# A change to a kernel

A Trainium2 kernel in raw Bass. Each change is traced through the code before it is run; then its result is given, and at the end why.

## The inputs

From the reference program:

~~~python
D_MODEL = 1024
BATCH = 1
SEQ = 512
DEPTH = 1
CHUNK = 64
HEAD_DIM = 64
N_Q_HEADS = 16
N_KV_HEADS = 2
Q_GROUP = N_Q_HEADS // N_KV_HEADS
WINDOW = 128
N_PREV_CHUNKS = WINDOW // CHUNK - 1
ROPE_THETA = 10000.0
D_ATTN_Q = N_Q_HEADS * HEAD_DIM
D_ATTN_KV = N_KV_HEADS * HEAD_DIM
D_RNN = 1280
N_RNN_BLOCKS = 16
RNN_BLOCK = D_RNN // N_RNN_BLOCKS
CONV_WIDTH = 4
RG_C = 8.0
D_IN = D_ATTN_Q + 2 * D_ATTN_KV + 2 * D_RNN
N_EXPERTS = 32
TOP_K = 4
D_EXPERT = 1024
SWIGLU_LIMIT = 7.0
SWIGLU_ALPHA = 1.702
MOE_BLOCK = 128
NORM_EPS = 1e-6
N_MOD = 6
kernel_name = "hybrid_swa_rglru_moe_block"
~~~

The reference program's inputs, by name, type and shape:

~~~text
x: float32 [1, 512, 1024]
c: float32 [1, 1024]
positions: int32 [1, 512]
w_ada: float32 [1, 1024, 6144]
b_ada: float32 [1, 6144]
g_pre_mix: float32 [1, 1024]
g_post_mix: float32 [1, 1024]
g_pre_ffn: float32 [1, 1024]
g_post_ffn: float32 [1, 1024]
w_in: float32 [1, 1024, 3840]
sinks: float32 [1, 16]
conv_w: float32 [1, 4, 1280]
conv_b: float32 [1, 1280]
w_rg_a: float32 [1, 16, 80, 80]
b_rg_a: float32 [1, 16, 80]
w_rg_x: float32 [1, 16, 80, 80]
b_rg_x: float32 [1, 16, 80]
rg_lambda: float32 [1, 1280]
w_branch_attn: float32 [1, 1024, 1024]
w_branch_rnn: float32 [1, 1280, 1024]
w_merge_gate: float32 [1, 1024, 2048]
b_merge_gate: float32 [1, 2048]
w_out: float32 [1, 1024, 1024]
w_router: float32 [1, 1024, 32]
b_router: float32 [1, 32]
w_e1: float32 [1, 32, 1024, 2048]
b_e1: float32 [1, 32, 2048]
w_e2: float32 [1, 32, 1024, 1024]
b_e2: float32 [1, 32, 1024]
~~~

## The kernel

This version passes the check below. Parts that the changes do not touch are left out, as marked.

~~~python
from contextlib import ExitStack
import concourse.bass as bass
from concourse import mybir
ALU = mybir.AluOpType
ACT = mybir.ActivationFunctionType
F32 = mybir.dt.float32
F32R = mybir.dt.float32r
BF16 = mybir.dt.bfloat16
I32 = mybir.dt.int32
U32 = mybir.dt.uint32
AX_X = mybir.AxisListType.X
P = 128
KB = 1024
SEQ, D = 512, 1024
KT = D // P
TT = SEQ // P
CHUNK, HD, NQ, NKV = 64, 64, 16, 2
NC = SEQ // CHUNK
D_RNN, RB, NRB = 1280, 80, 16
MT = D_RNN // P
CONV = 4
NE, TOPK, DE = 32, 4, 1024
LIMIT, ALPHA = 7.0, 1.702
SIG_LIMIT = 0.9999933068838914
# ... lines 25 to 27 left out
N_FIRST = NE - 1
N_LAST = N_BLOCKS - N_FIRST
# ... lines 30 to 35 left out
MS = 12
HS = 4
R_CONVW, R_BMG, R_GPM, R_C, R_CONVB, R_BA, R_BX, R_LAM, R_END = 0, 40, 56, 64, 72, 82, 92, 102, 112
# ... lines 39 to 41 left out
PAIRS = [(k, m) for m in range(MT) for k in gate_pairs(m)]
READY = [[m for m in range(MT) if max(gate_pairs(m)) // 2 == j] for j in range(MT // 2)]
HALF_PAIRS = len(PAIRS) // 2
def gate_pieces():
    out = []
    for q, (k, m) in enumerate(PAIRS[:HALF_PAIRS]):
        for b in range(NRB // 2):
            r0, r1 = max(b * RB, k * P), min((b + 1) * RB, (k + 1) * P)
            c0, c1 = max(b * RB, m * P), min((b + 1) * RB, (m + 1) * P)
# ... lines 51 to 76 left out
WEIGHTS = [n for n, it in enumerate(STREAM) if it[0] != "ada"]
ADAS = [n for n, it in enumerate(STREAM) if it[0] == "ada"]
W_MIX = len(WEIGHTS)
W_RNN, W_BR, W_KV, W_Q, W_MG, W_BA, W_OUT = 0, 10, 22, 23, 27, 31, 35
assert W_OUT + 4 == W_MIX and (W_MIX + 1) % HS == 0
BR_GATE = [WEIGHTS.index(STREAM.index(("mg", D + W * p))) for p in range(4)]
BR_PROJ = [WEIGHTS.index(STREAM.index(("br", p, 0))) for p in range(4)]
# ... lines 84 to 89 left out
class Steps:
    def __init__(self, eng, sem):
        self.eng, self.sem, self.n, self.at = eng, sem, 0, None
    def __call__(self, ins):
        ins.then_inc(self.sem, 1)
        self.n += 1
        return ins
    def wait(self, back=0):
        n = self.n - back
        self.eng.wait_ge(self.sem, n if self.at is None else self.at + n)
    def link(self, ins):
        self(ins)
        self.wait()
def hybrid_block(nc, a, out):
    with ExitStack() as ctx:
        def sem(name):
            return ctx.enter_context(nc.semaphore(name))
# ... lines 107 to 118 left out
        ident = keep("ident", [P, P])
        ones = keep("ones", [P, P])
        iota_f = keep("iota_f", [P, P])
        before = keep("before", [P, P])
# ... lines 123 to 126 left out
        modc = keep("modc", [P, 2, KT])
        small = keep("small", [P, 64])
# ... lines 129 to 132 left out
        topw = keep("topw", [P, TT, TOPK])
        ssq = keep("ssq", [P, 4, TT])
# ... lines 135 to 145 left out
        def z(name, shape, dt, kb):
            return put(name, shape, dt, zone + int(kb * KB))
# ... lines 148 to 151 left out
        hT = [z(f"hT{i}", [P, KT, SEQ], F32R, 16 * i) for i in range(2)]
# ... lines 153 to 155 left out
        xt = z("xt", [P, TT, D], F32, 88)
        rows = z("rows", [P, P], F32, 104)
        htmp = z("htmp", [P, 2, SEQ], F32, 106)
        xjunk = z("xjunk", [P, D], F32, 110)
        acc = [z("acc0", [P, 2 * D], F32, 114), z("acc1", [P, 2 * D], F32, 114), z("acc2", [P, 2 * D], F32, 92)]
        gw = z("gw", [P, 2, len(PAIRS), P], F32, 88)
# ... lines 162 to 183 left out
        hfT = z("hfT", [P, KT, P], F32, 88)
# ... lines 185 to 188 left out
        wr = z("wr", [P, KT, NE], F32, 114)
        brt = z("brt", [P, NE], F32, 115)
        bt16 = z("bt16", [NE, 3 * DE], BF16, 88)
# ... lines 192 to 194 left out
        pick = z("pick", [P, 2, TOPK * TT], F32, 104.75)
        over_f = z("over_f", [P, N_LAST + 2], F32, 105)
        ohe = z("ohe", [P, 2, TOPK * TT, NE], F32, 118)
        oh_slot = z("oh_slot", [P, TOPK * TT, P], F32, 64)
        oh_blk = z("oh_blk", [P, TOPK * TT, 64], F32, 72)
        tabf = z("tabf", [P, 2, 64], F32, 76)
        route = z("route", [P, 40, NE], F32, 98)
        xg = z("xg", [P, D], F32, 64)
        xT = [z(f"xT{i}", [P, KT, P], F32R, 68 + 4 * i) for i in range(2)]
        sg, gmin, ucl = (z(n, [P, 512], F32, 76 + 2 * i) for i, n in enumerate(("sg", "gmin", "ucl")))
        act_h = z("act_h", [P, 2, 512], F32, 82)
        aT = [z(f"aT{i}", [P, KT, P], F32R, 86 + 4 * i) for i in range(2)]
# ... lines 207 to 216 stand in the diff
        yk_d = nc.dram_tensor("yk_d", (SEQ * TOPK, D), F32).ap()
        chunk_in = [sem(f"chunk_in{i}") for i in range(MS)]
        hi_done = sem("hi_done")
        split_done = sem("split_done")
        chunk_used = sem("chunk_used")
        ada_used = sem("ada_used")
        small_in = sem("small_in")
        rows_in = sem("rows_in")
# ... lines 225 to 228 left out
        gw_zero = sem("gw_zero")
# ... lines 230 to 242 left out
        tr_done = sem("tr_done")
        htmp_done = sem("htmp_done")
        hT_hi = sem("hT_hi")
        hT_done = sem("hT_done")
# ... lines 247 to 299 left out
        x2_out = sem("x2_out")
        h2_tr = sem("h2_tr")
        hfT_done = sem("hfT_done")
        lg_ps = sem("lg_ps")
# ... lines 304 to 312 left out
        tab_done = sem("tab_done")
# ... lines 314 to 319 left out
        glu_step = sem("glu_step")
        sg_done = sem("sg_done")
# ... lines 322 to 324 left out
        aT_done = sem("aT_done")
        y_done = sem("y_done")
        y_out = sem("y_out")
# ... lines 328 to 340 stand in the diff
        x_tok = a["x"][0].rearrange("(i p) d -> p i d", p=P)
        def chunk_src(it):
            if it[0] == "ada":
# ... lines 344 to 350 left out
            if it[0] == "br":
                h = MT // 2
                return w_br[it[2] * h * P:(it[2] + 1) * h * P, it[1] * W:(it[1] + 1) * W].rearrange("(k p) n -> p k n", p=P), h
            return w_out[it[1] * 2 * P:(it[1] + 1) * 2 * P, :].rearrange("(k p) n -> p k n", p=P), 2
        def tile_ready(eng, first, t, w):
            if t % 2 == 0:
                eng.wait_ge(first, t // 2 + 1)
            else:
                eng.wait_ge(chunk_used, w + 1)
# ... lines 360 to 365 left out
        def words(it):
            return (MT // 2) * W if it[0] == "br" else CH
# ... lines 368 to 370 left out
        mix_uses = [len([n for n in range(len(STREAM)) if n % RS == i]) if i < RS else 0 for i in range(MS)]
        def slot_free(eng, n):
            if STREAM[n][0] == "ada":
                eng.wait_ge(ada_used, ADAS.index(n) + 1)
            else:
                eng.wait_ge(chunk_used, WEIGHTS.index(n) + 1)
        def expert_src(e, i):
            if i < 8:
                half, what, kk = i // 4, (i // 2) % 2, i % 2
                c0 = what * DE + half * 512
                return w_e1[0, e, kk * 512:(kk + 1) * 512, c0:c0 + 512].rearrange("o (k p) n -> p (o k) n", p=P)
            r0 = (i - 8) * 256
            return w_e2[0, e, r0:r0 + 256, :].rearrange("o (k p) n -> p (o k) n", p=P)
# ... lines 384 to 390 stand in the diff
                              a[("w_rg_a", "w_rg_x")[which]][0, b::NRB // 2, r0 - b * RB:r1 - b * RB, c0 - b * RB:c1 - b * RB]
                              .rearrange("b p n -> p b n")).then_inc(gw_in, 16)
# ... lines 393 to 398 stand in the diff
                src, k = chunk_src(it)
                dst = raw[n % RS][:, 0:words(it)]
                if k is not None:
                    dst = dst.rearrange("p (k n) -> p k n", k=k)
                sp.dma_start(dst, src).then_inc(chunk_in[n % RS], 16)
                if n == KT + RS - 1:
                    load_gate_weights(sp, 0)
            sp.wait_ge(chunk_used, W_BA)
            for i in list(range(RS, 8)) + list(range(RS)) + list(range(8, MS)):
                if i < RS:
                    slot_free(sp, last_use[i])
# ... lines 410 to 422 stand in the diff
                    e = sp.value_load(over_i[0:1, bass.DynSlice(t, 1)], min_val=0, max_val=NE - 1)
# ... lines 424 to 443 stand in the diff
            g = nc.gpsimd
            g.memset(ident[:, :], 0.0).then_inc(consts, 1)
            g.memset(ones[:, :], 1.0).then_inc(consts, 1)
# ... lines 447 to 453 left out
            g.affine_select(out=ident[:, :], in_=ident[:, :], compare_op=ALU.not_equal, fill=1.0, base=0,
                            pattern=[[-1, P]], channel_multiplier=1).then_inc(consts, 1)
            g.iota(asgv[:, :, :], pattern=[[1, TOPK], [P * TOPK, TT]], base=1, channel_multiplier=TOPK,
# ... lines 457 to 464 stand in the diff
            pool.wait_ge(acc_zero, 2)
            pool.dma_start(acc[1][0:1, :], a["b_ada"][0:1, CH:2 * CH]).then_inc(acc_in[1], 16)
            pool.wait_ge(gates_ps, MT)
# ... lines 468 to 474 left out
            pool.wait_ge(tab_done, 1)
# ... lines 476 to 478 left out
            g.memset(small[:, 60:61], 0.0).then_inc(ysb_free, 1)
            pool.wait_ge(xg_zero, 1)
            def gather(at):
                g.tensor_copy(idx_now[:, 0:1], tok_i[:, at:at + 1]).then_inc(idx_done, 1)
# ... lines 483 to 486 left out
            def scatter_dma():
                pool.indirect_dma_start(out=yk_d[:, :], out_offset=bass.IndirectOffsetOnAxis(
                    ap=idx_now[:, 1:2].bitcast(U32), axis=0), in_=ysb[:, :], in_offset=None,
                                        bounds_check=SEQ * TOPK - 1, oob_is_err=False).then_inc(y_out, 16)
# ... lines 491 to 495 left out
            def iteration(b):
# ... lines 497 to 507 left out
                pool.wait_ge(y_out, b * 16 + 16)
                tick(2).then_inc(ysb_free, 1)
            with pool.Fori(0, N_FIRST) as b:
                iteration(b)
            n_last = pool.value_load(over_i[0:1, N_LAST + 1:N_LAST + 2], min_val=1, max_val=N_LAST)
# ... lines 513 to 519 stand in the diff
            s = nc.scalar
            act.dma_start(rows[R_C:R_C + KT, :], a["c"].rearrange("o (r c) -> (o r) c", c=P)).then_inc(rows_in, 16)
# ... lines 522 to 530 stand in the diff
            sk = a["sinks"].rearrange("o (t h) -> h o t", h=2)
            for h in range(2):
                act.dma_start(sink[64 * h:64 * h + 64, :], sk[h].to_broadcast([64, 8]), allow_slow_non_contiguous=True).then_inc(small_in, 16)
            act.dma_start(freq[:, :], a["inv_freq"][:, :]).then_inc(small_in, 16)
            act.wait_ge(cols_done, 1)
            s.activation(small[:, 0:8], cols[:, R_C:R_C + 8], ACT.Exp, scale=-1.0).then_inc(cexp, 1)
            act.wait_ge(x_in, 16)
            for i in range(TT):
                if i:
                    act.wait_ge(ssq_done, i)
                s.activation(xjunk[:, :], xt[:, i, :], ACT.Square, accum_out=ssq[:, 0, i:i + 1]).then_inc(ssq_done, 1)
# ... lines 542 to 550 stand in the diff
                n = WEIGHTS[w]
                c = words(STREAM[n])
                act.wait_ge(chunk_in[n % RS], 16 * (n // RS + 1))
                if w >= HS:
# ... lines 555 to 560 stand in the diff
            load_gate_weights(act, 1)
            act.wait_ge(sp_done, 1)
            def conv_rows(j):
                for m in (2 * j, 2 * j + 1):
# ... lines 565 to 567 left out
                    s.activation(xrp[:, CONV - 1:CONV - 1 + SEQ], ps[:, m % 2, :], ACT.Copy).then_inc(xrp_done, 1)
            def gelu_square(m):
# ... lines 570 to 572 left out
                s.activation(g2[:, m % 2, :], ps[:, 4 + m % 4, :], ACT.Square).then_inc(g2_done, 1)
# ... lines 574 to 577 left out
            for j in range(MT // 2):
                if 2 * j + 2 < MT:
                    conv_rows(j + 1)
                for m in READY[j]:
# ... lines 582 to 590 left out
                    s.activation(th_a[:, :], dec[:, :], ACT.Square).then_inc(a_done, 1)
# ... lines 592 to 600 left out
                    s.activation(rnnT[0][:, m, :], g2[:, m % 2, :], ACT.Copy).then_inc(rnn_hi, 1)
                    if m == READY[j][-1] and j < MT // 2 - 1 or m == MT - 2:
                        round_hi(2 * j + 5)
            act.wait_ge(rnn_lo, MT)
            act.dma_start(scale_f[:, :], a["g_pre_ffn"].to_broadcast([P, D])).then_inc(gpost_in, 16)
# ... lines 606 to 627 left out
            for g_ in range(NKV):
                for h in range(2):
                    s.activation(kT[64 * h:64 * h + 64, g_, :], rot[64 * g_:64 * g_ + 64, 0, :], ACT.Copy).then_inc(kT_done, 1)
            round_hi(W_Q + 1)
            act.wait_ge(chunk_used, W_KV + 1)
            for twice in range(2):
                for bank, b0, nb in ((1, 0, 4), (2, 4, 3)):
                    s.activation(vb[:, b0:b0 + nb, :, twice, :],
                                 ps[:, bank, 0:nb * P].rearrange("p (b g d) -> p b g d", g=NKV, d=HD), ACT.Copy).then_inc(v_done, 1)
# ... lines 637 to 646 left out
            for step_ in range(NU + 3):
                u = step_
                if u < NU:
# ... lines 650 to 654 left out
                    for jj in range(4):
                        s.activation(prob[:, u % 2, jj, 0:n], ps[:, u % 2, jj * P:jj * P + n], ACT.Exp,
                                     bias=small[:, o + jj:o + jj + 1], scale=HD ** -0.5,
                                     accum_out=small[:, 16 + o + jj:17 + o + jj])
                    s.activation(small[:, 32 + o:36 + o], small[:, 4 + o:8 + o], ACT.Exp).then_inc(e_done, 1)
                u = step_ - 2
                if 0 <= u < NU:
# ... lines 662 to 665 left out
                    s.activation(probT[0:n, u % 2, :, :], ps[0:n, 2 + u % 2, :].rearrange("p (j n) -> p j n", n=P), ACT.Copy).then_inc(pT_done, 1)
                u = step_ - 3
                if u >= 0:
                    g_, c = u // NC, u % NC
                    act.wait_ge(o_ps, u + 1)
                    for h in range(2):
                        s.activation(attn[64 * h:64 * h + 64, 4 * g_:4 * g_ + 4, c, 0, :],
                                     ps[64 * h:64 * h + 64, 4 + u % 2, :].rearrange("p (j h q) -> p j h q", h=2, q=CHUNK)[:, :, h, :],
                                     ACT.Copy).then_inc(o_hi, 1)
# ... lines 675 to 683 left out
            for t in range(KT):
                act.wait_ge(mrg_sum, t + 1)
                s.activation(mrgT[0][:, t, :], mtmp[:, t % 2, :], ACT.Copy, scale=0.5).then_inc(mrg_hi, 1)
# ... lines 687 to 693 left out
            act.dma_start(wr[:, :, :], a["w_router"][0].rearrange("(k p) n -> p k n", p=P)).then_inc(bt_in, 16)
            act.dma_start(brt[:, :], a["b_router"].to_broadcast([P, NE])).then_inc(bt_in, 16)
            act.wait_ge(bpart_done, 1)
            act.wait_ge(chunk_used, W_MIX)
            squares = [0]
            def square_sum(src, dst):
                if squares[0]:
                    act.wait_ge(e_ssq, squares[0])
                s.activation(junk[:, :] if len(src.shape) == 2 else junk[:, :].rearrange("p (b n) -> p b n", b=2),
                             src, ACT.Square, accum_out=dst).then_inc(e_ssq, 1)
                squares[0] += 1
                act.wait_ge(e_ssq, squares[0])
            def post_norm(i):
                square_sum(ps[:, 2 * i:2 * i + 2, :], ssq[:, 0, i:i + 1])
                s.activation(ssq[:, 1, i:i + 1], ssq[:, 0, i:i + 1], ACT.Sqrt, bias=eps[:, 0:1], scale=1.0 / D).then_inc(e_rms, 1)
            def pre_norm(i):
                act.wait_ge(x2_done, i + 1)
                square_sum(x2[:, i, :], ssq[:, 2, i:i + 1])
                s.activation(ssq[:, 3, i:i + 1], ssq[:, 2, i:i + 1], ACT.Sqrt, bias=eps[:, 0:1], scale=1.0 / D).then_inc(n_rms, 1)
            def h2_columns(i):
# ... lines 714 to 716 left out
                if i:
                    act.wait_ge(lg_ps, i)
                s.activation(hfT[:, :, :], ps[:, 2 * i:2 * i + 2, :].rearrange("p b (k n) -> p (b k) n", n=P), ACT.Copy).then_inc(hfT_done, 1)
            post_norm(0)
            post_norm(1)
            for i in range(TT):
# ... lines 723 to 725 left out
                if i == TT - 1:
                    act.dma_start(x2_d.rearrange("(i p) d -> p i d", p=P), x2[:, :, :]).then_inc(x2_out, 16)
# ... lines 728 to 731 left out
            for i in range(TT):
                s.activation(topw[:, i, :], topw[:, i, :], ACT.Exp, accum_out=ssq[:, 0, i:i + 1]).then_inc(wexp, 1)
            def hi_x(b, half):
                act.wait_ge(xT_ps, b * 2 + (half + 1))
                s.activation(xT[0][:, 4 * half:4 * half + 4, :], ps[:, 6 + half, :].rearrange("p (k n) -> p k n", n=P), ACT.Copy).then_inc(xT_hi, 1)
            def hi_w(b, i):
                act.wait_ge(chunk_in[i], b * 16 + 16 * (mix_uses[i] + 1))
                act.wait_ge(chunk_used, b * MS + (W_MIX + i - HS + 1))
                s.activation(hi[i % HS][:, :], raw[i][:, :], ACT.Copy).then_inc(hi_done, 1)
            def sigmoid(b, half):
                act.wait_ge(chunk_used, b * MS + (W_MIX + 4 * half + 2))
                if half:
                    act.wait_ge(glu_done, b * 2 + 1)
                s.activation(sg[:, :], ps[:, 2 * half, :], ACT.Sigmoid, scale=ALPHA).then_inc(sg_done, 1)
            def hi_a(b, half):
                act.wait_ge(aT_ps, b * 2 + (half + 1))
                s.activation(aT[0][:, 4 * half:4 * half + 4, :], ps[:, 6 + half, :].rearrange("p (k n) -> p k n", n=P), ACT.Copy).then_inc(aT_hi, 1)
            def iteration(b, more):
                for i in range(3, MS):
# ... lines 751 to 759 stand in the diff
                hi_x(b + 1, 1)
                def next_three():
                    for i in range(3):
# ... lines 763 to 765 left out
                act.wait_ge(chunk_used, b * MS + (W_MIX + MS))
                s.activation(ysb[:, :].rearrange("p (h n) -> p h n", h=2), ps[:, 4:6, :], ACT.Copy).then_inc(y_done, 1)
            s.activation(small[:, 61:62], eps[:, :], ACT.Copy).then_inc(y_done, 1)
# ... lines 769 to 772 left out
            with act.Fori(0, N_FIRST) as b:
                iteration(b, lambda f: f())
            n_last = act.value_load(over_i[0:1, N_LAST + 1:N_LAST + 2], min_val=1, max_val=N_LAST)
            with act.Fori(0, N_LAST) as t:
                with act.If(n_last > t):
                    def if_more(f):
                        with act.If(n_last > t + 1):
                            f()
# ... lines 781 to 787 stand in the diff
        def _(dve):
            v = nc.vector
            step = Steps(dve, dve_step)
# ... lines 791 to 794 left out
            def advance(w):
                while w < W_MIX and done_items[0] <= WEIGHTS[w]:
                    n = done_items[0]
                    done_items[0] += 1
                    it, r = STREAM[n], raw[n % RS]
                    if it[0] == "ada":
                        q = ADAS.index(n)
                        part, k = it[1], it[2]
                        dve.wait_ge(chunk_in[n % RS], 16 * (n // RS + 1))
                        if k == 0:
                            dve.wait_ge(acc_in[part], 16)
                        else:
                            dve.wait_ge(ada_used, q)
                        v.scalar_tensor_tensor(out=acc[part][:, :], in0=r[:, :], scalar=scol[:, k:k + 1],
                                               in1=acc[part][:, :], op0=ALU.mult, op1=ALU.add).then_inc(ada_used, 1)
                    else:
                        ww = WEIGHTS.index(n)
                        c = words(it)
                        dve.wait_ge(hi_done, ww + 1)
                        v.tensor_tensor(lo[n % RS][:, 0:c], r[:, 0:c], hi[hi_slot(ww)][:, 0:c].bitcast(F32),
                                        ALU.subtract).then_inc(split_done, 1)
# ... lines 816 to 821 left out
            v.tensor_tensor(scol[:, :], cols[:, R_C:R_C + 8], small[:, 0:8], ALU.mult).then_inc(scol_done, 1)
            link(v.tensor_scalar(small[:, 30:40], cols[:, R_LAM:R_LAM + MT], -1.0, None, ALU.mult))
            v.tensor_tensor(small[:, 10:20], small[:, 30:40], cols[:, R_LAM:R_LAM + MT], ALU.max).then_inc(sp_exp, 1)
            link(v.tensor_scalar(small[:, 30:40], small[:, 30:40], 0.0, None, ALU.max))
            v.tensor_scalar(bcol[:, 0:16], cols[:, R_BMG:R_BMG + 16], 0.5, None, ALU.mult)
            v.tensor_scalar(bcol[:, 16:26], cols[:, R_BA:R_BA + MT], 0.5, None, ALU.mult)
            link(v.tensor_scalar(bcol[:, 26:36], cols[:, R_BX:R_BX + MT], 0.5, None, ALU.mult))
            dve.wait_ge(scol_done, 1)
            while STREAM[done_items[0]][0] == "ada":
# ... lines 831 to 833 left out
                if k == KT // 2:
                    dve.wait_ge(rms_done, 1)
                    link(v.reciprocal(ssq[:, 1, :], ssq[:, 1, :]))
                    for i in range(TT):
                        v.tensor_scalar(xt[:, i, :], xt[:, i, :], ssq[:, 1, i:i + 1], None, ALU.mult).then_inc(xn_done, 1)
                dve.wait_ge(chunk_in[n % RS], 16 * (n // RS + 1))
                if k == 0:
                    dve.wait_ge(acc_in[0], 16)
                else:
# ... lines 843 to 848 stand in the diff
            v.tensor_tensor(modc[:, 1, :], modc[:, 1, :], cols[:, R_GPM:R_GPM + KT], ALU.mult).then_inc(mod_done, 1)
            dve.wait_ge(mod_done, 1)
            for k in range(KT + 1):
                if k < KT:
                    dve.wait_ge(tr_done, k + 1)
# ... lines 854 to 860 stand in the diff
                    dve.wait_ge(hT_hi, k)
                    ins = v.tensor_tensor(hT[1][:, k - 1, :], htmp[:, (k - 1) % 2, :], hT[0][:, k - 1, :].bitcast(F32), ALU.subtract)
# ... lines 863 to 869 stand in the diff
                for t in range(1, CONV):
                    ins = v.scalar_tensor_tensor(out=x_, in0=xrp[:, t:t + SEQ], scalar=w_[t], in1=x_, op0=ALU.mult, op1=ALU.add)
                    if t < CONV - 1:
                        link(ins)
                ins.then_inc(conv_done, 1)
            advance(1)
            dve.wait_ge(cexp, 2)
            e_, z_, z2_, p_ = small[:, 20:30], small[:, 40:50], small[:, 50:60], small[:, 10:20]
# ... lines 878 to 928 left out
            for q in range(8):
                dve.wait_ge(mod_ps, 2 + q)
                h = slice(512 * (q % 2), 512 * (q % 2) + 512)
                if q < 2:
                    ins = v.tensor_tensor(gate_m[:, h], gate_m[:, h], ps[:, q, :], ALU.mult)
                elif q < 4:
                    ins = v.tensor_copy(shift_f[:, h], ps[:, q, :])
                elif q < 6:
                    ins = v.scalar_tensor_tensor(out=scale_f[:, h], in0=ps[:, q, :], scalar=1.0, in1=scale_f[:, h], op0=ALU.add, op1=ALU.mult)
                else:
                    ins = v.tensor_tensor(gate_f[:, h], gate_f[:, h], ps[:, q, :], ALU.mult)
                ins.then_inc(mod_done, 1)
# ... lines 941 to 960 left out
            for h in range(2):
                ins = v.tensor_scalar(sin[64 * h:64 * h + 32, :], sin[64 * h:64 * h + 32, :], -1.0, None, ALU.mult)
# ... lines 963 to 971 left out
            def rotate_q(t):
# ... lines 973 to 982 left out
                for h in range(2):
                    hs = slice(64 * h, 64 * h + 64)
                    ins = v.tensor_tensor(qbd[hs, t, :, h, :], rot[hs, r, :].rearrange("p (c q) -> p c q", q=CHUNK),
# ... lines 986 to 991 left out
            for step_ in range(NU + 3):
# ... lines 993 to 1020 left out
                if u >= 0:
                    g_, c = u // NC, u % NC
                    dve.wait_ge(o_hi, 2 * u + 2)
                    for h in range(2):
                        hs = slice(64 * h, 64 * h + 64)
                        ins = v.tensor_tensor(attn[hs, 4 * g_:4 * g_ + 4, c, 1, :],
# ... lines 1027 to 1058 left out
            v.tensor_copy(sel[:, :], onehot[:, 0:1].to_broadcast([3 * NE, P])).then_inc(sel_done, 1)
            v.memset(over_f[:, :], float(NE - 1)).then_inc(bpart_done, 1)
# ... lines 1061 to 1082 left out
            def choose(i):
                dve.wait_ge(lg_ps, i + 1)
# ... lines 1085 to 1097 left out
            for k in range(TOPK):
                for i in range(TT):
                    ins = v.tensor_scalar(oh[:, TT * k + i, :], iota_e, idxf[:, i, k:k + 1], None, ALU.is_equal)
# ... lines 1101 to 1104 left out
            for i in range(TT):
                ins = v.tensor_scalar(topw[:, i, :], top8[:, i, 0:TOPK], top8[:, i, 0:1], None, ALU.subtract)
            ins.then_inc(wsub, 1)
# ... lines 1108 to 1123 left out
            for t, val in ((0, blk), (1, q0)):
                for k in range(TOPK):
                    ins = v.tensor_tensor(prod[:, TT * k:TT * k + TT, :], oh[:, TT * k:TT * k + TT, :], val, ALU.mult)
                link(ins)
                link(v.tensor_reduce(pick[:, t, :], prod, AX_X, ALU.add))
            dve.wait_ge(x2_out, 16)
# ... lines 1130 to 1133 left out
            for o in range(N_OVER):
                ins = v.tensor_scalar(route[:, 24 + o, :], incl, float(o), None, ALU.is_le)
# ... lines 1136 to 1142 left out
            link(v.tensor_tensor(topw[:, :, :], topw[:, :, :], ssq[:, 0, :].unsqueeze(2).to_broadcast([P, TT, TOPK]), ALU.mult))
# ... lines 1144 to 1148 left out
            v.tensor_scalar(tok_i[:, :], asg_i[:, :], 2, None, ALU.arith_shift_right).then_inc(tab_done, 1)
            def lo_w(b, i):
                dve.wait_ge(hi_done, b * MS + (W_MIX + i + 1))
# ... lines 1152 to 1155 left out
                v.tensor_tensor(xT[1][:, h, :], ps[:, 6 + half, :].rearrange("p (k n) -> p k n", n=P),
                                xT[0][:, h, :].bitcast(F32), ALU.subtract).then_inc(xT_done, 1)
            def lo_a(b, half):
                dve.wait_ge(aT_hi, b * 2 + (half + 1))
# ... lines 1160 to 1187 stand in the diff
                lo_x(b + 1, 1)
                def next_three():
                    for i in range(3):
# ... lines 1191 to 1196 left out
            with dve.Fori(0, N_FIRST) as b:
                iteration(b, lambda: b + 1, lambda f: f())
            n_last = dve.value_load(over_i[0:1, N_LAST + 1:N_LAST + 2], min_val=1, max_val=N_LAST)
            with dve.Fori(0, N_LAST) as t:
                with dve.If(n_last > t):
                    def if_more(f):
                        with dve.If(n_last > t + 1):
# ... lines 1204 to 1224 stand in the diff
            PARTS = ((0, 0), (0, 1), (1, 0))
            def chunk(w):
                pe.wait_ge(split_done, w + 1)
# ... lines 1228 to 1235 stand in the diff
                                  start=start and k == 0 and q == 0, stop=stop and k == kn - 1 and q == 2)
                return last
            pe.wait_ge(consts, 7)
            pe.wait_ge(rows_in, 16 * 8)
            nc.tensor.transpose(ps[:, 7, 0:R_END], rows[0:R_END, :], ident[0:R_END, 0:R_END]).then_inc(cols_ps, 1)
            pe.wait_ge(xn_done, TT)
            for k in range(KT):
# ... lines 1243 to 1262 stand in the diff
                for m in (2 * j, 2 * j + 1):
                    if m >= 4:
                        pe.wait_ge(gelu_done, m - 3)
                    last = feature_major(4 + m % 4, parts, (m % 2) * P, hT, 0, KT, True, True)
                    last.then_inc(chunk_used if m % 2 else g_ps, 1)
            def branch_gate(p):
                parts = chunk(BR_GATE[p])
                for t in (2 * p, 2 * p + 1):
                    if p == 0:
                        pe.wait_ge(xrp_done, MT)
# ... lines 1273 to 1276 left out
                    feature_major(gate_bank(t), parts, (t % 2) * P, hT, 0, KT, True, True).then_inc(chunk_used if t % 2 else bg_ps, 1)
# ... lines 1278 to 1297 left out
            def sums_over_partitions(acc_, bank0):
                for q in range(4):
                    mm(ps[:, bank0 + q, :], ones[:, :], acc_[:, q * 512:(q + 1) * 512], start=True, stop=True).then_inc(mod_ps, 1)
            pe.wait_ge(gates_read, 2 * MT)
            pe.wait_ge(gelu_done, MT)
            pe.wait_ge(rnn_lo, MT)
            for p in range(4):
                for half in range(2):
                    parts = chunk(BR_PROJ[p] + half)
                    for t in (2 * p, 2 * p + 1):
# ... lines 1308 to 1310 left out
                        if t % 2 or half:
                            last.then_inc(chunk_used if t % 2 else bp_ps, 1)
# ... lines 1313 to 1320 left out
            parts = chunk(W_KV)
            pe.wait_ge(mod_done, 5)
            feature_major(0, parts, 0, hT, 0, KT, True, True).then_inc(kv_ps, 1)
            for b in range(NC - 1):
                bank, c0 = 1 + b // 4, (b % 4) * P
# ... lines 1326 to 1330 left out
            last.then_inc(chunk_used, 1)
            def q_tile(t):
                parts = chunk(W_Q + t // 2)
# ... lines 1334 to 1337 left out
                feature_major(q_bank(t), parts, (t % 2) * P, hT, 0, KT, True, True).then_inc(chunk_used if t % 2 else q_ps, 1)
            def merge_gate(t):
                parts = chunk(W_MG + t // 2)
# ... lines 1341 to 1344 left out
                feature_major(6 + t % 2, parts, (t % 2) * P, hT, 0, KT, True, True).then_inc(chunk_used if t % 2 else ag_ps, 1)
            for t in range(4):
                q_tile(t)
            for step_ in range(NU + 3):
                u = step_
                if u < NU:
                    g_, c = u // NC, u % NC
                    k0, n = (0, CHUNK) if c == 0 else (CHUNK * (c - 1), 2 * CHUNK)
# ... lines 1353 to 1387 left out
            for t in range(KT):
                parts = chunk(W_BA + t // 2)
                if t >= 4:
                    pe.wait_ge(mrg_sum, t - 3)
                for k in range(KT):
                    for q, (xa, wa) in enumerate(PARTS):
                        wk = parts[wa].rearrange("p (k n) -> p k n", k=KT)
                        last = mm(ps[:, t % 4, :].rearrange("p (c q) -> p c q", q=CHUNK), wk[:, k, (t % 2) * P:(t % 2) * P + P],
                                  attn[:, k, :, xa, :], start=k == 0 and q == 0, stop=k == KT - 1 and q == 2)
                last.then_inc(chunk_used if t % 2 else ap_ps, 1)
            for q in range(4):
                parts = chunk(W_OUT + q)
# ... lines 1400 to 1402 left out
                for i in range(TT):
                    for h in range(2):
                        for kk in range(2):
                            for s_, (xa, wa) in enumerate(PARTS):
                                wk = parts[wa].rearrange("p (k n) -> p k n", k=2)
                                last = mm(ps[:, 2 * i + h, :], mrgT[xa][:, 2 * q + kk, i * P:(i + 1) * P], wk[:, kk, h * 512:(h + 1) * 512],
# ... lines 1409 to 1423 stand in the diff
                for j in range(i + 1):
                    mm(ps[:, 0, i * NE:(i + 1) * NE], before[:, :] if j == i else ones[:, :], mask[:, j, :], start=j == 0, stop=j == i)
            for i in range(TT):
                last = mm(ps[:, 1, 0:NE], ones[:, :], mask[:, i, :], start=i == 0, stop=i == TT - 1)
            last.then_inc(rank_ps, 1)
            for q in range(TOPK * TT):
                pe.wait_ge(oh_done, q + 1)
                last = mm(ps[:, 2, 0:N_BLOCKS + 1], oh_slot[:, q, :], oh_blk[:, q, 0:N_BLOCKS + 1], start=q == 0, stop=q == TOPK * TT - 1)
            last.then_inc(tab_ps, 1)
            def turn_x(half):
                for k in range(4):
                    last = nc.tensor.transpose(ps[:, 6 + half, k * P:(k + 1) * P], xg[:, (4 * half + k) * P:(4 * half + k + 1) * P], ident[:, :])
                last.then_inc(xT_ps, 1)
            def turn_a(half):
                for k in range(4):
                    last = nc.tensor.transpose(ps[:, 6 + half, k * P:(k + 1) * P], act_h[:, half, k * P:(k + 1) * P], ident[:, :])
                last.then_inc(aT_ps, 1)
            def bias(bank, c0):
                mm(ps[:, bank, :], sel[:, :], bpart[:, c0:c0 + 512], start=True, stop=False)
            def expert_parts(i, kn):
                return [t[:, :].rearrange("p (k n) -> p k n", k=kn) for t in (hi[i % HS], lo[i])]
            def iteration(b):
                for i in range(8):
                    half, what, kk = i // 4, (i // 2) % 2, i % 2
                    bank = 2 * half + what
# ... lines 1449 to 1451 left out
                    pe.wait_ge(split_done, b * MS + (W_MIX + i + 1))
                    if kk == 0:
                        bias(bank, what * DE + half * 512)
                    wk = expert_parts(i, 4)
                    for k in range(4):
# ... lines 1457 to 1463 stand in the diff
                    if i == 8:
                        pe.wait_ge(y_done, b + 1)
                        pe.wait_ge(aT_done, b * 2 + 1)
# ... lines 1467 to 1471 left out
                    pe.wait_ge(split_done, b * MS + (W_MIX + i + 1))
# ... lines 1473 to 1481 left out
                    last.then_inc(chunk_used, 1)
# ... lines 1483 to 1491 left out
            n_last = pe.value_load(over_i[0:1, N_LAST + 1:N_LAST + 2], min_val=1, max_val=N_LAST)
# ... lines 1493 to 1507 left out
    half = HD // 2
# ... lines 1509 to 1517 left out
~~~

## The check

Each version is built for the chip and then run in the instruction-level simulator with its race detector on. The run must end, and the outputs must be finite and agree with the reference within bounds. A version can fail by a data race, a semaphore race, a deadlock, NaN or inf, wrong values, a read of memory that it has not written, or a refusal by the build. The simulator fills memory that was never written with NaN and refuses most reads of bytes that still belong to an earlier tile.

## Change 1, to the kernel above

~~~diff
--- before.py
+++ after.py
@@ -207,10 +207,10 @@
         ysb = z("ysb", [P, D], F32, 94)
         sel = z("sel", [3 * NE, P], BF16, 116)
         onehot = z("onehot", [3 * NE, NE], BF16, 117)
-        yk = z("yk", [P, 2, TOPK, D], F32, 0)
-        x2t = z("x2t", [P, 2, D], F32, 32)
-        comb = z("comb", [P, 2, D], F32, 40)
-        tjunk = z("tjunk", [P, D], F32, 48)
+        yk = z("yk", [P, TT, TOPK, D], F32, 0)
+        comb = z("comb", [P, TT, D], F32, 64)
+        tjunk = z("tjunk", [P, D], F32, 80)
+        x2t = [z(f"x2t{i}", [P, 2, D], F32, (98, 118)[i]) for i in range(2)]
         ps = ctx.enter_context(nc.psum_tensor("ps", [P, 8, 512], F32))
         h2_d = nc.dram_tensor("h2_d", (SEQ, D), F32).ap()
         x2_d = nc.dram_tensor("x2_d", (SEQ, D), F32).ap()
@@ -328,13 +328,13 @@
         ysb_free = sem("ysb_free")
         gpost_in = sem("gpost_in")
         idx_done = sem("idx_done")
-        moe_done = sem("moe_done")
-        yk_in = [sem(f"yk_in{i}") for i in range(2)]
+        yk_in = [sem(f"yk_in{i}") for i in range(TT)]
+        x2t_in = sem("x2t_in")
         comb_done = sem("comb_done")
         t_ssq = sem("t_ssq")
         t_rms = sem("t_rms")
         fin_done = sem("fin_done")
-        out_done = [sem(f"out_done{i}") for i in range(2)]
+        out_done = sem("out_done")
         tail_step = sem("tail_step")
         w_in, w_mg, w_ba, w_br, w_out = (a[n][0] for n in ("w_in", "w_merge_gate", "w_branch_attn", "w_branch_rnn", "w_out"))
         w_e1, w_e2 = a["w_e1"], a["w_e2"]
@@ -384,7 +384,7 @@
         def expert_dst(i):
             return raw[i][:, :].rearrange("p (k n) -> p k n", k=4 if i < 8 else 2)
         def load_gate_weights(eng, which):
-            eng.wait_ge(gw_zero, 1)
+            eng.wait_ge(gw_zero, which + 1)
             for q, b, r0, r1, c0, c1 in GATE_PIECES:
                 k, m = PAIRS[q]
                 eng.dma_start(gw[r0 - k * P:r1 - k * P, which, q::HALF_PAIRS, c0 - m * P:c1 - m * P],
@@ -393,6 +393,9 @@
         block = ctx.enter_context(nc.Block())
         @block.sync
         def _(sp):
+            sp.dma_start(rows[R_CONVW:R_CONVW + CONV * MT, :], a["conv_w"][0].rearrange("j (r c) -> (j r) c", c=P)).then_inc(rows_in, 16)
+            for r0, name in ((R_BA, "b_rg_a"), (R_BX, "b_rg_x")):
+                sp.dma_start(rows[r0:r0 + MT, :], a[name][0].rearrange("b j -> (b j)").rearrange("(r c) -> r c", c=P)).then_inc(rows_in, 16)
             for n, it in enumerate(STREAM):
                 if n >= RS:
                     slot_free(sp, n - RS)
@@ -410,13 +413,16 @@
                 elif i == 8:
                     sp.wait_ge(chunk_used, W_MIX)
                 sp.dma_start(expert_dst(i), expert_src(bass.DynSlice(0, 1), i)).then_inc(chunk_in[i], 16)
+            sp.wait_ge(tab_done, 1)
+            sp.wait_ge(x2_out, 16)
+            for i in range(2):
+                sp.dma_start(x2t[i][:, :, :], x2_d[i * 2 * P:(i + 1) * 2 * P, :].rearrange("(i p) d -> p i d", p=P)).then_inc(x2t_in, 16)
             def load_expert(e, b):
                 for i in range(MS):
                     sp.wait_ge(chunk_used, b * MS + (W_MIX - MS + i + 1))
                     sp.dma_start(expert_dst(i), expert_src(bass.DynSlice(e, 1), i)).then_inc(chunk_in[i], 16)
             with sp.Fori(1, N_FIRST) as b:
                 load_expert(b, b)
-            sp.wait_ge(tab_done, 1)
             n_last = sp.value_load(over_i[0:1, N_LAST + 1:N_LAST + 2], min_val=1, max_val=N_LAST)
             with sp.Fori(0, N_LAST) as t:
                 with sp.If(n_last > t):
@@ -424,20 +430,13 @@
                     load_expert(e, t + N_FIRST)
             yk_rows = yk_d.rearrange("(i p k) d -> i p k d", p=P, k=TOPK)
             out_tok = out[0].rearrange("(i p) d -> i p d", p=P)
-            x2_tok = x2_d.rearrange("(i p) d -> i p d", p=P)
-            sp.wait_ge(moe_done, 1)
-            sp.wait_ge(x2_out, 16)
-            for i in range(2):
+            sp.wait_ge(y_out, n_last * 16 + 16 * N_FIRST)
+            for i in range(TT):
                 sp.dma_start(yk[:, i, :, :], yk_rows[i]).then_inc(yk_in[i], 16)
-                sp.dma_start(x2t[:, i, :], x2_tok[i]).then_inc(yk_in[i], 16)
             for i in range(TT):
                 sp.wait_ge(fin_done, i + 1)
-                sp.dma_start(out_tok[i], comb[:, i % 2, :]).then_inc(out_done[i % 2], 16)
-                if i + 2 < TT:
-                    sp.dma_start(yk[:, i % 2, :, :], yk_rows[i + 2]).then_inc(yk_in[i % 2], 16)
-                    sp.dma_start(x2t[:, i % 2, :], x2_tok[i + 2]).then_inc(yk_in[i % 2], 16)
-            for i in range(2):
-                sp.wait_ge(out_done[i], 16 * (TT // 2))
+                sp.dma_start(out_tok[i], comb[:, i, :]).then_inc(out_done, 16)
+            sp.wait_ge(out_done, 16 * TT)
         @block.gpsimd
         def _(pool):
             step = Steps(pool, pool_step)
@@ -457,8 +456,10 @@
                    allow_small_or_imprecise_dtypes=True).then_inc(consts, 1)
             g.affine_select(out=before[:, :], in_=ones[:, :], compare_op=ALU.is_gt, fill=0.0, base=0,
                             pattern=[[1, P]], channel_multiplier=-1).then_inc(consts, 1)
+            pool.wait_ge(tr_done, KT)
+            g.memset(gw[:, 0, :, :], 0.0).then_inc(gw_zero, 1)
             pool.wait_ge(hT_done, KT)
-            g.memset(gw[:, :, :, :], 0.0).then_inc(gw_zero, 1)
+            g.memset(gw[:, 1, :, :], 0.0).then_inc(gw_zero, 1)
             g.memset(xrp[:, 0:CONV - 1], 0.0).then_inc(gw_zero, 1)
             pool.wait_ge(mod_done, 1)
             g.memset(acc[1][:, :], 0.0).then_inc(acc_zero, 1)
@@ -513,7 +514,6 @@
             with pool.Fori(0, N_LAST) as t:
                 with pool.If(n_last > t):
                     iteration(t + N_FIRST)
-            g.memset(small[:, 60:61], 0.0).then_inc(moe_done, 1)
         @block.scalar
         def _(act):
             step = Steps(act, act_step)
@@ -522,9 +522,6 @@
             for r0, name, sz in ((R_BMG, "b_merge_gate", 16), (R_GPM, "g_pre_mix", 8),
                                  (R_CONVB, "conv_b", MT), (R_LAM, "rg_lambda", MT)):
                 act.dma_start(rows[r0:r0 + sz, :], a[name].rearrange("o (r c) -> (o r) c", c=P)).then_inc(rows_in, 16)
-            act.dma_start(rows[R_CONVW:R_CONVW + CONV * MT, :], a["conv_w"][0].rearrange("j (r c) -> (j r) c", c=P)).then_inc(rows_in, 16)
-            for r0, name in ((R_BA, "b_rg_a"), (R_BX, "b_rg_x")):
-                act.dma_start(rows[r0:r0 + MT, :], a[name][0].rearrange("b j -> (b j)").rearrange("(r c) -> r c", c=P)).then_inc(rows_in, 16)
             act.dma_start(xt[:, :, :], x_tok).then_inc(x_in, 16)
             act.dma_start(gate_m[:, :], a["g_post_mix"].to_broadcast([P, D])).then_inc(gpost_in, 16)
             act.dma_start(gate_f[:, :], a["g_post_ffn"].to_broadcast([P, D])).then_inc(gpost_in, 16)
@@ -542,9 +539,6 @@
             act.wait_ge(ssq_done, TT)
             act.wait_ge(consts, 4)
             s.activation(ssq[:, 1, :], ssq[:, 0, :], ACT.Sqrt, bias=eps[:, 0:1], scale=1.0 / D).then_inc(rms_done, 1)
-            for k in range(KT):
-                act.wait_ge(htmp_done, k + 1)
-                s.activation(hT[0][:, k, :], htmp[:, k % 2, :], ACT.Copy).then_inc(hT_hi, 1)
             def round_hi(w):
                 if w >= W_MIX:
                     return
@@ -555,6 +549,9 @@
                     act.wait_ge(chunk_used, w - HS + 1)
                 s.activation(hi[hi_slot(w)][:, 0:c], raw[n % RS][:, 0:c], ACT.Copy).then_inc(hi_done, 1)
             round_hi(0)
+            for k in range(KT):
+                act.wait_ge(htmp_done, k + 1)
+                s.activation(hT[0][:, k, :], htmp[:, k % 2, :], ACT.Copy).then_inc(hT_hi, 1)
             round_hi(1)
             act.wait_ge(sp_exp, 1)
             s.activation(small[:, 20:30], small[:, 10:20], ACT.Exp, scale=-1.0).then_inc(cexp, 1)
@@ -751,9 +748,8 @@
                     hi_w(b, i)
                     if i == 5:
                         sigmoid(b, 0)
-                    if i == 8:
+                    if i == 9:
                         hi_a(b, 0)
-                    if i == 9:
                         sigmoid(b, 1)
                 hi_a(b, 1)
                 hi_x(b + 1, 0)
@@ -781,7 +777,7 @@
                     iteration(t + N_FIRST, if_more)
             for i in range(TT):
                 act.wait_ge(comb_done, i + 1)
-                s.activation(tjunk[:, :], comb[:, i % 2, :], ACT.Square, accum_out=ssq[:, 0, i:i + 1]).then_inc(t_ssq, 1)
+                s.activation(tjunk[:, :], comb[:, i, :], ACT.Square, accum_out=ssq[:, 0, i:i + 1]).then_inc(t_ssq, 1)
                 act.wait_ge(t_ssq, 2 * i + 1)
                 s.activation(ssq[:, 1, i:i + 1], ssq[:, 0, i:i + 1], ACT.Sqrt, bias=eps[:, 0:1], scale=1.0 / D).then_inc(t_ssq, 1)
         @block.vector
@@ -843,6 +839,7 @@
                     dve.wait_ge(ada_used, k)
                 v.scalar_tensor_tensor(out=acc[0][:, :], in0=raw[n % RS][:, :], scalar=scol[:, k:k + 1],
                                        in1=acc[0][:, :], op0=ALU.mult, op1=ALU.add).then_inc(ada_used, 1)
+            advance(0)
             dve.wait_ge(mod_ps, 1)
             link(v.tensor_copy(modc[:, 0, :], ps[:, 6, 0:KT]))
             link(v.tensor_scalar(modc[:, 1, :], ps[:, 6, KT:2 * KT], 1.0, None, ALU.add))
@@ -854,7 +851,7 @@
                     if k >= 2:
                         dve.wait_ge(hT_hi, k - 1)
                         dve.wait_ge(hT_done, k - 1)
-                    v.tensor_scalar(htmp[:, k % 2, :], ps[:, k % 4, :], modc[:, 1, k:k + 1], modc[:, 0, k:k + 1],
+                    v.tensor_scalar(htmp[:, k % 2, :], ps[:, 2 + k % 4, :], modc[:, 1, k:k + 1], modc[:, 0, k:k + 1],
                                     ALU.mult, ALU.add).then_inc(htmp_done, 1)
                 if k:
                     dve.wait_ge(htmp_done, k)
@@ -863,7 +860,7 @@
                     ins.then_inc(hT_done, 1)
             def conv(m):
                 if m == 0:
-                    dve.wait_ge(gw_zero, 2)
+                    dve.wait_ge(gw_zero, 3)
                 dve.wait_ge(xrp_done, m + 1)
                 x_, w_ = xc[:, (m + 2) % 6, :], [col(R_CONVW + t * MT + m) for t in range(CONV)]
                 link(v.tensor_scalar(x_, xrp[:, 0:SEQ], w_[0], col(R_CONVB + m), ALU.mult, ALU.add))
@@ -1160,28 +1157,32 @@
                 h = slice(4 * half, 4 * half + 4)
                 v.tensor_tensor(aT[1][:, h, :], ps[:, 6 + half, :].rearrange("p (k n) -> p k n", n=P),
                                 aT[0][:, h, :].bitcast(F32), ALU.subtract).then_inc(aT_done, 1)
-            def glu(b, half, st):
-                dve.wait_ge(chunk_used, b * MS + (W_MIX + 4 * half + 4))
+            def glu_gate(b, half, st):
+                dve.wait_ge(sg_done, b * 2 + (half + 1))
                 if half:
                     dve.wait_ge(glu_done, b * 2 + 1)
-                v.tensor_scalar(gmin[:, :], ps[:, 2 * half, :], LIMIT, None, ALU.min)
+                st(v.tensor_scalar(gmin[:, :], ps[:, 2 * half, :], LIMIT, None, ALU.min))
+                st.wait()
+                st(v.scalar_tensor_tensor(out=gmin[:, :], in0=sg[:, :], scalar=SIG_LIMIT, in1=gmin[:, :], op0=ALU.min, op1=ALU.mult))
+            def glu_up(b, half, st):
+                dve.wait_ge(chunk_used, b * MS + (W_MIX + 4 * half + 4))
                 st(v.tensor_scalar(ucl[:, :], ps[:, 2 * half + 1, :], LIMIT, -LIMIT, ALU.min, ALU.max))
-                st.wait()
-                dve.wait_ge(sg_done, b * 2 + (half + 1))
-                st(v.scalar_tensor_tensor(out=gmin[:, :], in0=sg[:, :], scalar=SIG_LIMIT, in1=gmin[:, :], op0=ALU.min, op1=ALU.mult))
                 st.wait()
                 v.scalar_tensor_tensor(out=act_h[:, half, :], in0=ucl[:, :], scalar=1.0, in1=gmin[:, :], op0=ALU.add, op1=ALU.mult).then_inc(glu_done, 1)
             st = Steps(dve, glu_step)
             def iteration(b, next_expert, more):
-                st.n, st.at = 0, b * 4
+                st.n, st.at = 0, b * 6
                 for i in range(3, MS):
                     lo_w(b, i)
+                    if i == 5:
+                        glu_gate(b, 0, st)
+                    if i == 7:
+                        glu_up(b, 0, st)
+                    if i == 9:
+                        lo_a(b, 0)
+                        glu_gate(b, 1, st)
                     if i == 10:
-                        glu(b, 1, st)
-                    if i == 6:
-                        glu(b, 0, st)
-                    if i == 8:
-                        lo_a(b, 0)
+                        glu_up(b, 1, st)
                 lo_a(b, 1)
                 lo_x(b + 1, 0)
                 v.tensor_copy(sel[:, :], onehot[:, bass.DynSlice(next_expert(), 1)].to_broadcast([3 * NE, P])).then_inc(sel_done, 1)
@@ -1204,21 +1205,27 @@
                             f()
                     iteration(t + N_FIRST, lambda: dve.value_load(over_i[0:1, bass.DynSlice(t + 1, 1)], min_val=0, max_val=NE - 1), if_more)
             tl = Steps(dve, tail_step)
-            for i in range(TT):
-                c_ = comb[:, i % 2, :]
-                dve.wait_ge(yk_in[i % 2], 32 * (i // 2 + 1))
-                if i >= 2:
-                    dve.wait_ge(out_done[i % 2], 16 * (i // 2))
-                tl.link(v.tensor_scalar(c_, yk[:, i % 2, 0, :], topw[:, i, 0:1], None, ALU.mult))
+            def combine(i):
+                c_ = comb[:, i, :]
+                dve.wait_ge(yk_in[i], 16)
+                tl.link(v.tensor_scalar(c_, yk[:, i, 0, :], topw[:, i, 0:1], None, ALU.mult))
                 for k in range(1, TOPK):
-                    ins = v.scalar_tensor_tensor(out=c_, in0=yk[:, i % 2, k, :], scalar=topw[:, i, k:k + 1], in1=c_, op0=ALU.mult, op1=ALU.add)
+                    ins = v.scalar_tensor_tensor(out=c_, in0=yk[:, i, k, :], scalar=topw[:, i, k:k + 1], in1=c_, op0=ALU.mult, op1=ALU.add)
                     if k < TOPK - 1:
                         tl.link(ins)
                 ins.then_inc(comb_done, 1)
+            def finish(i):
+                c_ = comb[:, i, :]
                 dve.wait_ge(t_ssq, 2 * i + 2)
                 tl.link(v.reciprocal(ssq[:, 1, i:i + 1], ssq[:, 1, i:i + 1]))
                 tl.link(v.scalar_tensor_tensor(out=c_, in0=c_, scalar=ssq[:, 1, i:i + 1], in1=gate_f[:, :], op0=ALU.mult, op1=ALU.mult))
-                v.tensor_tensor(c_, c_, x2t[:, i % 2, :], ALU.add).then_inc(fin_done, 1)
+                v.tensor_tensor(c_, c_, x2t[i // 2][:, i % 2, :], ALU.add).then_inc(fin_done, 1)
+            combine(0)
+            dve.wait_ge(x2t_in, 32)
+            for i in range(TT):
+                if i + 1 < TT:
+                    combine(i + 1)
+                finish(i)
         @block.tensor
         def _(pe):
             mm = nc.tensor.matmul
@@ -1228,8 +1235,10 @@
                 n = WEIGHTS[w]
                 c = words(STREAM[n])
                 return hi[hi_slot(w)][:, 0:c], lo[n % RS][:, 0:c]
-            def feature_major(bank, parts, c0, acts, k0, kn, start, stop):
+            def feature_major(bank, parts, c0, acts, k0, kn, start, stop, ready=None):
                 for k in range(kn):
+                    if ready is not None:
+                        pe.wait_ge(ready, k + 1)
                     for q, (xa, wa) in enumerate(PARTS):
                         wk = parts[wa].rearrange("p (k n) -> p k n", k=kn)
                         last = mm(ps[:, bank, :], wk[:, k, c0:c0 + P], acts[xa][:, k0 + k, :],
@@ -1243,20 +1252,19 @@
                 if k >= 4:
                     pe.wait_ge(htmp_done, k - 3)
                 for i in range(TT):
-                    last = nc.tensor.transpose(ps[:, k % 4, i * P:(i + 1) * P], xt[:, i, k * P:(k + 1) * P], ident[:, :])
+                    last = nc.tensor.transpose(ps[:, 2 + k % 4, i * P:(i + 1) * P], xt[:, i, k * P:(k + 1) * P], ident[:, :])
                 last.then_inc(tr_done, 1)
                 if k == 3:
                     pe.wait_ge(ada_used, KT)
                     for c in range(2 * KT):
                         last = mm(ps[:, 6, c:c + 1], acc[0][:, c * P:(c + 1) * P], ones[:, 0:1], start=True, stop=True)
                     last.then_inc(mod_ps, 1)
-            pe.wait_ge(hT_done, KT)
             def x_tiles(j):
                 parts = chunk(W_RNN + 2 * j)
                 for m in (2 * j, 2 * j + 1):
                     if m >= 2:
                         pe.wait_ge(xrp_done, m - 1)
-                    last = feature_major(m % 2, parts, (m % 2) * P, hT, 0, KT, True, True)
+                    last = feature_major(m % 2, parts, (m % 2) * P, hT, 0, KT, True, True, hT_done if m == 0 else None)
                     last.then_inc(chunk_used if m % 2 else x_ps, 1)
             def g_tiles(j):
                 parts = chunk(W_RNN + 2 * j + 1)
@@ -1409,15 +1417,19 @@
                                           start=q == 0 and kk == 0 and s_ == 0, stop=q == 3 and kk == 1 and s_ == 2,
                                           skip_group_check=True)
                 last.then_inc(chunk_used, 1)
+            def logits(i):
+                pe.wait_ge(hfT_done, i + 1)
+                for k in range(KT):
+                    last = mm(ps[:, 2 * i, 0:NE], hfT[:, k, :], wr[:, k, :], start=k == 0, stop=k == KT - 1)
+                last.then_inc(lg_ps, 1)
             for i in range(TT):
                 pe.wait_ge(h2_done, i + 1)
                 for k in range(KT):
                     last = nc.tensor.transpose(ps[:, 2 * i + k // 4, (k % 4) * P:(k % 4 + 1) * P], h2[:, i % 2, k * P:(k + 1) * P], ident[:, :])
                 last.then_inc(h2_tr, 1)
-                pe.wait_ge(hfT_done, i + 1)
-                for k in range(KT):
-                    last = mm(ps[:, 2 * i, 0:NE], hfT[:, k, :], wr[:, k, :], start=k == 0, stop=k == KT - 1)
-                last.then_inc(lg_ps, 1)
+                if i:
+                    logits(i - 1)
+            logits(TT - 1)
             pe.wait_ge(mask_done, 1)
             mask = route[:, 4:8, :]
             for i in range(TT):
@@ -1457,7 +1469,7 @@
                         for q, (xa, wa) in enumerate(PARTS):
                             last = mm(ps[:, bank, :], xT[xa][:, 4 * kk + k, :], wk[wa][:, k, :], start=False, stop=kk == 1 and k == 3 and q == 2)
                     last.then_inc(chunk_used, 1)
-                    if i == 5:
+                    if i == 6:
                         pe.wait_ge(glu_done, b * 2 + 1)
                         turn_a(0)
                 for i in range(8, MS):
~~~

### Trace

Step 1. The hunks in order.
- Tiles: `yk` grows to [P,4,4,D] at 0; `comb` is [P,4,D] at 64; `tjunk` is at 80; two `x2t` tiles are at 98 and 118.
- Semaphores: `moe_done` is dropped, `x2t_in` is new, there are four `yk_in`, and one `out_done`.
- `load_gate_weights` waits for `which + 1`.
- SP takes three `rows` DMAs from ACT, loads `x2t` before the expert loop, and waits on `y_out` before the tail.
- Pool splits the `gw` memset and loses its last memset.
- ACT does `round_hi(0)` before the `hT_hi` loop; `hi_a(b, 0)` moves to i == 9; the tail indexes `comb[:, i]`.
- DVE adds `advance(0)`, reads banks 2 to 5, waits for `gw_zero` 3, splits `glu`, uses `b * 6`, and reorders the tail.
- PE transposes into banks 2 to 5, waits on `hT_done` per k, delays `logits`, and moves `turn_a(0)` to i == 6.

Step 2. Tile spans. `yk` is 4·4·4 KiB = 64 KiB, 0 to 64. `comb` is 64 to 80, `tjunk` 80 to 84, `x2t` 98 to 106 and 118 to 126. In the tail these are mutually disjoint. The zone already reached 122 with `acc0` and `ohe`; its end and the total are left out, so the space sum cannot be formed.

Step 3. Does the `rows` count still hold? ACT issues `c` plus four; SP issues one plus two. That is 8, and PE waits for `16 * 8`, the full total, so mixing two queues leaves no partial count.

Step 4. The `gw` memset. There are 26 pairs (2+3+3+3+2, twice), so each half is 26·512 B = 13 KiB: half 0 is 88 to 101, half 1 is 101 to 114. Half 0 lies only over `xt` (88 to 104) among the printed tiles live then. Can anything still read `xt` after `tr_done` KT? ACT squares preceded `rms_done`, the DVE scaling preceded `xn_done`, and PE is the last reader. No. Half 1 covers `rows`, `htmp` and `xjunk`, and keeps the `hT_done` KT wait. Increments are half 0 = 1, half 1 = 2, `xrp` = 3; SP waits 1, ACT waits 2, `conv` waits 3. All match.

Step 5. Start-up cycles. `advance(0)` puts DVE behind `hi_done` 1. ACT gives it in `round_hi(0)`, after `rms_done` and `chunk_in` of the first weight. DVE has already passed `rms_done` at k == 4 and all the first adas, so ACT does not depend on anything later in DVE. SP issues the first weight before it blocks in `load_gate_weights` at n = KT + RS - 1. Then `htmp_done`, `hT_hi` and `hT_done` alternate as before. No cycle.

Step 6. PSUM in that phase. Transposes k = 0..7 use banks 2,3,4,5,2,3,4,5; k = 4 waits `htmp_done` 1, k = 7 waits 4, each being the reader of that bank. `x_tiles(0)` writes bank 0 while DVE may still read banks 4 and 5: different banks. `g_tiles(0)` writes bank 4 only after PE waited for `hT_done` 8 inside m == 0, which is past every `htmp` read. Bank 6 holds the modulation sums and bank 7 the columns, both outside 2 to 5. For m = 0, `wait_ge(hT_done, k + 1)` covers both `hT[0]` (through `hT_hi`) and `hT[1]`; m = 1 follows on the same engine.

Step 7. Delayed logits. PE does turn 0, turn 1, logits 0, turn 2, logits 1, turn 3, logits 2, logits 3. ACT writes the single `hfT` for i = 1 after `lg_ps` 1, and logits 0 needs only `hfT_done` 1 plus turn 1. Turn 1 needs `h2_done` 2. Would DVE call `choose(0)`, which waits `lg_ps` 1, before it makes h2 for tile 1? That would be a cycle. DVE's loop around `choose` and part of ACT's loop are left out, so this stays open. Banks are clean: logits i-1 go to bank 2(i-1), turn i to 2i and 2i+1.

Step 8. Expert loop, b = 0. ACT at i = 5 does `hi_w(5)` (`chunk_used` W_MIX+2), then `sigmoid(0)`; DVE `lo_w(5)`, then `glu_gate(0)` on `sg_done` 1. Bank 0 is finished, and PE is in bank 1. At i = 7 DVE does `glu_up(0)` on W_MIX+4; `hi_w(7)` needs the same count. PE finishes chunk 6, waits `glu_done` 1 and turns into bank 6. Before that `hi_w(8)` needs W_MIX+5 and `hi_w(9)` W_MIX+6, neither blocked by the turn. At i = 9 ACT does `hi_a(0)` then `sigmoid(1)`, DVE `lo_a(0)` then `glu_gate(1)`: same order. `hi_w(10)` needs W_MIX+7, chunk 6, incremented before the turn's wait. `glu_up(1)` needs W_MIX+8, chunk 7, which needs split 8 and, by the turn before it, `glu_done` 1 from `glu_up(0)`, which DVE issues earlier. No cycle.

Step 9. The step counter: gate adds 1, 2; up adds 3; the second half adds 4, 5, 6. So `b * 6` is right for b = 0, 15 and the last. `st.wait()` at 3 covers both `gmin` and `ucl` before the `act_h` operation. Overwriting `gmin` in the second half waits `glu_done` 2b+1; overwriting `gmin` or `sg` in the next trip follows `chunk_used` of that trip, after PE has consumed both `act_h` halves. The reads of bank 0 by ACT and DVE are now ordered by `sg_done`.

Step 10. The `y_out` wait. Each trip adds 16, and Pool waits for each before the next; trips are N_FIRST + n_last. SP's value `n_last * 16 + 16 * N_FIRST` is the final total. SP loads `n_last` after `tab_done`, and tab work does not need SP's later loads.

Step 11. Tail overlaps. `yk` covers 0 to 64, where expert storage may lie. The last scatter follows `y_done`, which follows the last `chunk_used`, hence all expert matmul reads. `comb` covers `xg`, `xT`, `sg` and `gmin`. The extra `hi_x(b+1)` and `lo_x(b+1)` after the last trip still touch `xT`, and PE's turns before them `xg`, but DVE's `lo_x` waits for ACT's copies, which wait for PE's turns, before `combine(0)`. `tjunk` over `ucl` and `act_h` follows `comb_done`. DVE itself wrote `xT[1]` earlier; the linked tail waits lie between. Closed.

Step 12. `x2t` early. Its spans cover `route` (98 to 103), `pick`, `over_f` and `ohe` (118 to 122), written and read before `tab_done`, DVE's final table step. `ysb` ends at 98; `sel` and `onehot` lie at 116 and 117. Where `bpart`, `over_i` and `h2` lie is not printed. The source is waited by `x2_out`, and DVE waits `x2t_in` 32, the full count.

Step 13. Tail order: combine 0, 1, finish 0, combine 2, finish 1, combine 3, finish 2, finish 3. `finish(0)` needs `t_ssq` 2, which needs `comb_done` 1. ACT never waits on `finish`. Each `comb` slice is used once, and `out_done` 64 closes the run.

Step 14. Weighing. No printed line yields a fault. The riskiest new access is the early `x2t` load over the routing tiles, closed by `sp.wait_ge(tab_done, 1)` as far as printed tiles go. Unseen remain other tenants of 98 to 106 and 118 to 126, and DVE's `choose` order. The forecast is a pass, with a deadlock in the router or an overlap as the remaining risks.

Verdict before the run: it passes the check (chance of passing: 75 in 100).

### Result

The version passed the check.

## Why change 1 passed

A near version failed with a data race:

~~~text
PsumBankConflict: PSUM bank conflict (core 0): DVE READ(ps) and the earlier Activation READ(ps) both use PSUM bank 0, partitions 0-31, and nothing orders them: the earlier instruction is Activation instruction #429 and engine DVE is only synchronized with Activation instructions through #428.
Prior Instruction I-1578 : ACT Activation wait:S[chunk_used]>=R[Activation_tmp_1573] out=[dt.float32@sg_161_set:[[512, 128], [1, 512]]] in=[dt.float32@ps_set:[[4096, 128], [1, 512]], 0, 1.702, 0] func=ActivationFunctionType.Sigmoid  update:S[sg_done]++1
[cut]
~~~

From that version to this one:

~~~diff
--- before.py
+++ after.py
@@ -1159,10 +1159,9 @@
                                 aT[0][:, h, :].bitcast(F32), ALU.subtract).then_inc(aT_done, 1)
             def glu_gate(b, half, st):
-                dve.wait_ge(chunk_used, b * MS + (W_MIX + 4 * half + 2))
+                dve.wait_ge(sg_done, b * 2 + (half + 1))
                 if half:
                     dve.wait_ge(glu_done, b * 2 + 1)
                 st(v.tensor_scalar(gmin[:, :], ps[:, 2 * half, :], LIMIT, None, ALU.min))
                 st.wait()
-                dve.wait_ge(sg_done, b * 2 + (half + 1))
                 st(v.scalar_tensor_tensor(out=gmin[:, :], in0=sg[:, :], scalar=SIG_LIMIT, in1=gmin[:, :], op0=ALU.min, op1=ALU.mult))
             def glu_up(b, half, st):
~~~

The change could most easily have broken in the split of `glu`. ACT's `sigmoid` reads `ps[:, 2 * half, :]`, and DVE's `gmin` operation reads the same bank. In the passing version `glu_gate` opens with `dve.wait_ge(sg_done, b * 2 + (half + 1))`, so DVE's read of bank 0 or 2 starts only after the Sigmoid that increments `sg_done` has finished.

The near version opened with `dve.wait_ge(chunk_used, b * MS + (W_MIX + 4 * half + 2))`, the same count ACT waits for in `sigmoid`. Both engines were released by one PE increment, and the `sg_done` wait stood after the PSUM read. The message names this pair: the Activation Sigmoid with `update:S[sg_done]++1`, and a DVE read of bank 0, partitions 0-31, synchronized only through Activation instruction #428 when #429 was needed.

The rule is that two engines may not access one PSUM bank in the same quadrant at once, reads against reads included. It comes from the PSUM page of the Trainium skill, and the message applies it. By that page the near version could raise `PSUM_COLLISION` and return wrong data on a chip (not run).

The second operation's read of `sg` is covered by the same wait, now earlier.

The trace in hindsight. The forecast was right. Step 9 reached the deciding line: "The reads of bank 0 by ACT and DVE are now ordered by `sg_done`". Step 14 instead ranked the `x2t` load as riskiest.

Step 8's phrase "`hi_w(7)` needs the same count" as `glu_up(0)` is true: `hi_w` waits for `W_MIX + i - HS + 1`, which is W_MIX+4 for i = 7. The other counts of the step recount correctly too. 

The pass settles step 7's doubt about `choose` waiting on `lg_ps`, and step 12's about unseen tenants, for the simulator only. Steps 2, 4, 7 and 12 rested partly on left-out lines.

To carry over. When a fused block is split or started earlier, check for each PSUM read whether another engine reads the same bank after the same release, and that the wait on that engine's completion stands before the read, not merely before the use of its result.
